# A change to a kernel

A Trainium2 kernel in Tile for eight cores. Each change is traced through the code before it is run; then its result is given, and at the end why.

## The inputs

From the reference program:

~~~python
D_MODEL = 1024
BATCH = 1
SEQ = 2048
DEPTH = 1
SSM_HEADS = 16
SSM_HEAD_DIM = 64
SSM_INNER = SSM_HEADS * SSM_HEAD_DIM
SSM_GROUPS = 4
SSM_HEADS_PER_GROUP = SSM_HEADS // SSM_GROUPS
SSM_STATE = 128
SSM_CONV = 4
SSM_CHUNK = 128
SSM_CONV_DIM = SSM_INNER + 2 * SSM_GROUPS * SSM_STATE
ATTN_HEAD_DIM = 64
ATTN_SLOTS = 8
ATTN_PATTERNS = ((128, 1), (512, 4), (2048, 16))
ATTN_GROUPS = len(ATTN_PATTERNS)
ATTN_Q_WIDTH = ATTN_GROUPS * ATTN_SLOTS * ATTN_HEAD_DIM
ATTN_KV_WIDTH = ATTN_SLOTS * ATTN_HEAD_DIM
ATTN_BLOCK = 128
SC_WIDTH = 512
SC_CONV = 3
N_BRANCH = 3
NORM_EPS = 1e-6
SPLITS = (
    SSM_INNER,
    SSM_CONV_DIM,
    SSM_HEADS,
    ATTN_Q_WIDTH,
    ATTN_KV_WIDTH,
    ATTN_KV_WIDTH,
    ATTN_KV_WIDTH,
    SC_WIDTH,
    SC_WIDTH,
    SC_WIDTH,
    SC_WIDTH,
    N_BRANCH * D_MODEL,
)
IN_WIDTH = sum(SPLITS)
SPLIT_OFFSETS = tuple(int(o) for o in np.cumsum(SPLITS)[:-1])
kernel_name = "hybrid_ssd_dilated_attn_shortconv"
def setup_float32(seed: int = 0) -> dict:
    key = jax.random.key(0)
    ks = jax.random.split(key, 16)
    def nrm(k, shape, scale):
        return jax.random.normal(k, shape, jnp.float32) * scale
    x = nrm(ks[0], (BATCH, SEQ, D_MODEL), 1.0)
    norm_pre = 1.0 + nrm(ks[1], (DEPTH, D_MODEL), 0.05)
    norm_post = 1.0 + nrm(ks[2], (DEPTH, D_MODEL), 0.05)
    w_in = nrm(ks[3], (DEPTH, D_MODEL, IN_WIDTH), D_MODEL ** -0.5)
    ssm_conv_w = nrm(ks[4], (DEPTH, SSM_CONV, SSM_CONV_DIM), SSM_CONV ** -0.5)
    ssm_conv_b = nrm(ks[5], (DEPTH, SSM_CONV_DIM), 0.01)
    dt0 = jnp.exp(jax.random.uniform(ks[6], (DEPTH, SSM_HEADS), jnp.float32,
                                     math.log(1e-3), math.log(1e-1)))
    dt_bias = dt0 + jnp.log(-jnp.expm1(-dt0))
    a_log = jnp.log(jax.random.uniform(ks[7], (DEPTH, SSM_HEADS), jnp.float32, 1.0, 16.0))
    d_skip = 1.0 + nrm(ks[8], (DEPTH, SSM_HEADS), 0.05)
    ssm_norm = 1.0 + nrm(ks[9], (DEPTH, SSM_INNER), 0.05)
    sc_conv_w = nrm(ks[10], (DEPTH, SC_CONV, SC_WIDTH), SC_CONV ** -0.5)
    p_ssm = nrm(ks[11], (DEPTH, SSM_INNER, D_MODEL), SSM_INNER ** -0.5)
    p_attn = nrm(ks[12], (DEPTH, ATTN_KV_WIDTH, D_MODEL), ATTN_KV_WIDTH ** -0.5)
    p_sc = nrm(ks[13], (DEPTH, SC_WIDTH, D_MODEL), SC_WIDTH ** -0.5)
    w_out = nrm(ks[14], (DEPTH, D_MODEL, D_MODEL), D_MODEL ** -0.5)
    return {"x": x, "norm_pre": norm_pre, "norm_post": norm_post, "w_in": w_in,
            "ssm_conv_w": ssm_conv_w, "ssm_conv_b": ssm_conv_b, "dt_bias": dt_bias,
            "a_log": a_log, "d_skip": d_skip, "ssm_norm": ssm_norm, "sc_conv_w": sc_conv_w,
            "p_ssm": p_ssm, "p_attn": p_attn, "p_sc": p_sc, "w_out": w_out}
def setup_float32(seed=0):
    import zlib
    import numpy as np
    out = dict(_drawn_inputs(seed))
    spreads = {}
    factors = {'ssm_conv_b': 6.037, 'd_skip': 9.164}
    for name, (base, spread) in spreads.items():
        noise = np.random.default_rng([zlib.crc32(name.encode()), seed]).standard_normal(out[name].shape)
        drawn = base * np.exp(spread * noise) if base else spread * noise
        out[name] = __import__('jax').numpy.asarray(drawn.astype(out[name].dtype))
    for name, factor in factors.items():
        out[name] = (out[name] * factor).astype(out[name].dtype)
    return out
def setup_inputs():
    return {k: jnp.asarray(v).astype(jnp.bfloat16) for k, v in setup_float32(0).items()}
~~~

## The kernel

This version passes the check below. Parts that the changes do not touch are left out, as marked.

~~~python
from concourse import mybir
import concourse.bass as bass
from concourse.libnrt import PhysicalAddress, get_dma_mask_from_physical, logical_to_physical_core_id
BF = mybir.dt.bfloat16
F = mybir.dt.float32
ACT = mybir.ActivationFunctionType
OP = mybir.AluOpType
AX = mybir.AxisListType
G = [list(range(8))]
NEG = -1.0e30
EPS = 1e-6
def input_shard_spec():
    return {}
def kernel(tc, ins, outs):
# ... lines 15 to 17 left out
    w_in = ins["w_in"]
    pid = nc.sync.partition_id()
    from contextlib import ExitStack
    es = ExitStack()
    with es:
        cp = es.enter_context(tc.sbuf_pool(name="const", bufs=1))
        big = es.enter_context(tc.sbuf_pool(name="big", bufs=1))
        wk = es.enter_context(tc.sbuf_pool(name="wk", bufs=1))
        ps = es.enter_context(tc.psum_pool(name="ps", bufs=1))
        def bank(tag, bufs, dt=F, cols=512):
            return ps.tile([128, cols], dt, name="ps_" + tag, tag=tag, bufs=bufs)
        bA = lambda dt=F, cols=512: bank("A", 3, dt, cols)
        bB = lambda dt=F, cols=512: bank("B", 3, dt, cols)
        bC = lambda dt=F, cols=512: bank("C", 2, dt, cols)
        def after(a, b, sync=False):
            cls = mybir.DependencyClass.Sync if sync else mybir.DependencyClass.NoSync
            tc.add_manual_dep(a.ins, b.ins.name, mybir.DependencyInfo(cls, mybir.DependencyReason.DATA), reason="order")
            return a
        prev_mm = [None]
        def chain(i):
            if prev_mm[0] is not None:
                after(i, prev_mm[0])
            prev_mm[0] = i
            return i
        def mm(*a, **k):
            return chain(nc.tensor.matmul(*a, **k))
# ... lines 44 to 55 stand in the diff
        wms = []
        def load_wm(i):
            t = big.tile([128, 8, 512], BF, name="wm", tag="wm", bufs=2)
            wms.append(t)
            return nc.sync.dma_start(out=t[:], in_=wi[:, :, 8208 + 512 * i:8208 + 512 * (i + 1)])
        bco = (pid % 2) * 512 + (pid // 2) * 128
        p128 = [0 + pid * 128, 1024 + pid * 128, 2048 + bco]
# ... lines 63 to 65 left out
        def load_w(t, gate=None):
            if t < 3:
                d = [nc.sync.dma_start(out=w1[:, :, t * 128:(t + 1) * 128], in_=wi[:, :, bass.ds(p128[t], 128)])]
            else:
                j = t - 3
                c0 = t * 128
                d = [nc.sync.dma_start(out=w1[:, :, c0:c0 + 64], in_=wi[:, :, bass.ds(lo[j] + pid * 64, 64)]),
                     nc.sync.dma_start(out=w1[:, :, c0 + 64:c0 + 128], in_=wi[:, :, bass.ds(hi[j] + pid * 64, 64)])]
            if gate is not None:
                for i in d:
# ... lines 76 to 82 stand in the diff
        nc.scalar.dma_start(out=hp[:, 0, :], in_=ins["dt_bias"][0:1, :].to_broadcast([128, 16]))
        nc.scalar.dma_start(out=hp[:, 1, :], in_=ins["a_log"][0:1, :].to_broadcast([128, 16]))
        prow = cp.tile([128, 128], BF, name="prow")
        nc.vector.memset(prow[:], 0.0)
        nc.scalar.dma_start(out=prow[8:16, :], in_=ins["ssm_norm"][0].rearrange("(k p) -> k p", p=128))
        cw = ins["ssm_conv_w"][0]
        cbias = ins["ssm_conv_b"]
        gbco = (apid % 2) * 512 + (apid // 2) * 128
        for i, o in enumerate((apid * 128, 1024 + gbco)):
            nc.scalar.dma_start(out=prow[16 + 5 * i:20 + 5 * i, :], in_=cw[:, bass.ds(o, 128)])
            nc.scalar.dma_start(out=prow[20 + 5 * i:21 + 5 * i, :], in_=cbias[:, bass.ds(o, 128)])
        nc.scalar.dma_start(out=prow[31:34, 64:128], in_=ins["sc_conv_w"][0][:, bass.ds(apid * 64, 64)])
        dsk2 = cp.tile([1, 2], BF, name="dsk2")
        nc.scalar.dma_start(out=dsk2[:], in_=ins["d_skip"][:, bass.ds(apid * 2, 2)])
        npost = cp.tile([128, 1024], BF, name="npost")
# ... lines 98 to 100 left out
        onesf = cp.tile([128, 128], F, name="onesf")
        tri = cp.tile([128, 128], F, name="tri")
        id2 = cp.tile([64, 32], BF, name="id2")
        mask1 = cp.tile([128, 256], BF, name="mask1")
        nc.vector.memset(onesf[:], 1.0)
        nc.vector.memset(onesb[:], 1.0)
        nc.gpsimd.affine_select(ident[:], onesb[:], pattern=[[1, 128]], compare_op=OP.is_equal, fill=0.0, base=0, channel_multiplier=-1)
        nc.gpsimd.affine_select(tri[:], onesf[:], pattern=[[1, 128]], compare_op=OP.is_ge, fill=0.0, base=0, channel_multiplier=-1)
        nc.vector.tensor_scalar(nident[:], ident[:], scalar1=-1.0, scalar2=None, op0=OP.mult)
        nc.vector.tensor_tensor(id2[:], in0=ident[0:64, 0:32], in1=ident[0:64, 32:64], op=OP.add)
        nc.vector.memset(mask1[:], 0.0)
        nc.gpsimd.affine_select(mask1[:, 0:128], mask1[:, 0:128], pattern=[[1, 128]], compare_op=OP.is_ge, fill=NEG, base=0, channel_multiplier=-1)
        nc.gpsimd.affine_select(mask1[:, 128:256], mask1[:, 128:256], pattern=[[-1, 128]], compare_op=OP.is_ge, fill=NEG, base=0, channel_multiplier=1)
        epsc = cp.tile([128, 3], F, name="epsc")
        nc.vector.memset(epsc[:, 0:1], EPS)
        nc.vector.memset(epsc[:, 1:2], 4 * EPS)
        nc.vector.memset(epsc[:, 2:3], 1.0)
        negh = cp.tile([128, 2], F, name="negh")
        nc.vector.memset(negh[:, 0:1], -0.5)
        nc.vector.memset(negh[:, 1:2], -1.0)
        npp = bB(BF, 1024)
# ... lines 122 to 142 stand in the diff
            tp = bA(BF, 1024)
            for k in range(8):
                tr(tp[:, k * 128:(k + 1) * 128], xn[:, k * 128:(k + 1) * 128], ident[:])
            tpv = tp[:].rearrange("p (k i t) -> p i k t", k=8, i=2)
            for i in range(2):
                hev.append(nc.vector.tensor_tensor(
                    hT[:, 2 * a + i], in0=tpv[:, i], in1=npc[:].unsqueeze(2).to_broadcast([128, 8, 64]), op=OP.mult))
        with tc.collective(replica_groups=G, shared_outs=[bigA[:, 4096 * u:4096 * (u + 1)] for u in range(4)], sems=4) as cc:
            for u in range(4):
                inc = cc.remote_dma_broadcast_einops(
                    bigA[:, 4096 * u:4096 * (u + 1)].rearrange("p (r f) -> p r f", r=8), hT[:, u].rearrange("p k t -> p (k t)"),
                    remote_sem=cc.sems[u], repeat="R p f -> S p R f")
            for u in range(4):
                cc.wait_inc(cc.sems[u], inc, acquire=[bigA[:, 4096 * u:4096 * (u + 1)]])
        pps = bB(BF, 1024)
        nc.vector.tensor_copy(prow[64:65, :].rearrange("o (h p) -> o h p", h=2), dsk2[0:1, :].unsqueeze(2).to_broadcast([1, 2, 64]))
# ... lines 159 to 178 left out
        with tc.collective(replica_groups=G, shared_outs=[plr[:]], sems=1) as cc:
            (rv,) = cc.sems
            inc = cc.remote_dma_broadcast_einops(plr[:], pl[:].rearrange("p s b a h -> p s (b a h)"), remote_sem=rv, rearrange="R p S f -> S p R f")
            trig_dt = cc.last_trigger
            cc.wait_inc(rv, inc, acquire=[plr[:]])
# ... lines 184 to 192 left out
        def merge_half(i, half, late=False):
            wm = wms[i]
            pt = bA()
            for q in range(2):
                c = half * 2 + q
                for k in range(8):
                    m = mm(pt[:, q * 256:(q + 1) * 256], wm[:, k, c * 128:(c + 1) * 128], hT[:, :, k, :], start=k == 0, stop=k == 7)
            dst = gt[:, i * 4 + half * 2:i * 4 + half * 2 + 2, :]
            pv = pt[:].rearrange("p (a b) -> p a b", a=2)
            if late:
                exps.append(after(nc.scalar.activation(dst, pv, ACT.Tanh, scale=0.5), exp_tab[0]))
            else:
                silu(dst, pv, ACT.Tanh, scale=0.5)
            return m
        m00 = merge_half(0, 0)
        m01 = merge_half(0, 1)
        for t in (XS, T4, T1, T2):
            load_w(t, m00)
        after(load_wm(1), m01, True)
# ... lines 212 to 217 stand in the diff
        def proj(t, u):
# ... lines 219 to 226 stand in the diff
        H = slice(64, 128)
        L = slice(0, 64)
        big4 = {}
        for nm in ("xs", "B", "C", "z"):
            big4[nm] = wk.tile([128, 2048], BF, name="f_" + nm, tag="f_" + nm)
# ... lines 232 to 241 stand in the diff
            for u in range(4):
                pt = proj(t, u)
                if ti == 0 and u == 0:
                    tr(pps[:, 0:128], prow[:], ident[:])
                    nc.vector.tensor_copy(pc[:], pps[:, 0:128])
                nc.scalar.copy(raw[:, 4 + 512 * u:4 + 512 * (u + 1)], pt[:])
                ca = wk.tile([128, 512], F, name="ca", tag="ca", bufs=2)
                nc.scalar.activation(ca[:], raw[:, 4 + 512 * u:4 + 512 * (u + 1)], ACT.Identity, scale=pc[:, pb + 3:pb + 4], bias=pc[:, pb + 4:pb + 5])
                for j in range(3):
                    nc.vector.scalar_tensor_tensor(ca[:], in0=raw[:, 1 + j + 512 * u:1 + j + 512 * (u + 1)], scalar=pc[:, pb + j:pb + j + 1], in1=ca[:], op0=OP.mult, op1=OP.add)
                silu(dst[:, S512(u)], ca[:])
            if ti == 0:
                with tc.collective(replica_groups=G, shared_outs=[bcd[:]], sems=1) as cc:
                    (rv,) = cc.sems
                    inc = cc.remote_dma_broadcast_einops(bcd[:], bcown[:], remote_sem=rv, repeat="R p f -> S R p f")
                    cc.wait_inc(rv, inc, acquire=[bcd[:]])
        grp = (pid // 2) * 2
        nc.sync.dma_start(out=BT[:], in_=bcd[bass.ds(grp, 1)].rearrange("o p f -> (o p) f"))
        nc.sync.dma_start(out=CT[:], in_=bcd[bass.ds(grp + 1, 1)].rearrange("o p f -> (o p) f"))
        qk = big.tile([128, 16384], BF, name="qk", tag="qk")
        qT = qk[:, 0:6144].rearrange("p (g t) -> p g t", g=3)
        kT = qk[:, 6144:8192]
        vT = qk[:, 8192:10240]
        vt = qk[:, 10240:16384].rearrange("p (b f) -> p b f", f=128)
# ... lines 266 to 272 stand in the diff
        after(nc.vector.memset(cu[H, 0:2], 0.0), hev[3])
        after(nc.vector.memset(kT[64:65, :], 1.0), hev[3])
        after(nc.gpsimd.memset(vt[:, :, 64:128], 1.0), trig_dt)
        def v8(ap):
            return ap.rearrange("p (s t) -> p s t", s=8)
        def t_unit(j, u):
            sl = S512(u)
            pt = proj(T1 + j, u)
            dst = (qT[L, 0, sl], qT[L, 1, sl], qT[L, 2, sl], kT[L, sl], vT[L, sl])[j]
# ... lines 282 to 284 left out
            if j == 3:
                nc.vector.tensor_copy(dst, pt[L, :])
            else:
                nc.scalar.copy(dst, pt[L, :])
            if j == 1:
                nc.vector.tensor_tensor(cu[H, 2 + 512 * u:2 + 512 * (u + 1)], in0=pt[H, :], in1=qT[H, 0, sl], op=OP.mult)
            elif j == 2:
                nc.vector.tensor_tensor(gss[H, sl], in0=pt[H, :], in1=gss[H, sl], op=OP.mult)
            elif j == 3:
                silu(gss[H, sl], pt[H, :])
            else:
                silu(gsa[H, sl], pt[H, :])
        dt32 = cp.tile([128, 16, 2], F, name="dt32")
        a32 = cp.tile([128, 16, 2], F, name="a32")
        ncs = cp.tile([128, 32], F, name="ncs")
        dec = cp.tile([128, 16, 2], F, name="dec")
        cdec = cp.tile([128, 32], F, name="cdec")
        cst = cp.tile([64, 128], BF, name="cst")
        plv = plr[:].rearrange("p (j s) (b a h) -> p s b a j h", s=2, b=2, a=2)
        for b, d in ((0, dt32), (1, a32)):
            dv = d[:].rearrange("p (a i j) h -> p a i j h", a=2, i=2)
# ... lines 306 to 315 stand in the diff
                c = 4 * q + i
                tr(tp[:, i * 128:(i + 1) * 128], xsT[:, c * 128:(c + 1) * 128], ident[:])
            nc.vector.tensor_tensor(
                xdt[:, 4 * q:4 * q + 4, :, :].rearrange("p c h d -> p (c h) d"), in0=tp[:, 0:512].rearrange("p (c d) -> p c d", d=64),
                in1=dt32[:, 4 * q:4 * q + 4, :].rearrange("p c h -> p (c h)").unsqueeze(2).to_broadcast([128, 8, 64]), op=OP.mult)
        def b_tr(q):
            tp = bB(BF, 1024)
# ... lines 323 to 325 left out
            nc.scalar.copy(Bt[:, 8 * q:8 * q + 8, :].rearrange("p c n -> p (c n)"), tp[:])
        v2v = vT.rearrange("p (n i r) -> p n r i", n=4, r=4)
        v3v = vT.rearrange("p (i r) -> p r i", r=16)
        def v_tr(g):
            tp = bB(BF, 1024)
            for b in range(16):
                src = (vT[L, b * 128:(b + 1) * 128], v2v[L, b // 4, b % 4, :], v3v[L, b, :])[g]
                tr(tp[:, b * 64:(b + 1) * 64], src, ident[0:64, 0:64])
            nc.scalar.copy(vt[:, g * 16:(g + 1) * 16, 0:64], tp[:].rearrange("p (b d) -> p b d", d=64))
        def short_conv(u):
            sl = S512(u)
            sa = wk.tile([128, 512], F, name="sa", tag="ca", bufs=2)
            nc.vector.tensor_scalar(sa[H, :], cu[H, 2 + 512 * u:2 + 512 * (u + 1)], scalar1=pc[H, 33:34], scalar2=None, op0=OP.mult)
            for j in range(2):
                nc.vector.scalar_tensor_tensor(sa[H, :], in0=cu[H, j + 512 * u:j + 512 * (u + 1)], scalar=pc[H, 31 + j:32 + j], in1=sa[H, :], op0=OP.mult, op1=OP.add)
            nc.gpsimd.tensor_tensor(tok(acsend, u, H), in0=v8(sa[H, :]), in1=v8(gss[H, sl]), op=OP.mult)
        q2v = qT[:, 1, :].rearrange("p (n i r) -> p n r i", n=4, r=4)
        k2v = kT.rearrange("p (m r) -> p r m", r=4)
        q2w = qT[:, 1, :].rearrange("p (m r) -> p r m", r=4)
# ... lines 345 to 356 stand in the diff
                steps.append((16 + n * 4 + r, q2v[L, n, r, :], k2v[L, r, max(0, n - 1) * 128:(n + 1) * 128], n == 0))
        for r in range(16):
            steps.append((32 + r, q3v[L, r, :], k3v[L, r, :], True))
        mstep_.append(mstep)
        def z_unit(u):
# ... lines 362 to 365 left out
        for half in range(2):
            m1l = merge_half(1, half)
        after(load_wm(3), m1l, True)
        for u in range(4):
# ... lines 370 to 380 stand in the diff
            xs_tr(u)
        csp = bB()
        a32f = a32[:].rearrange("p c h -> p (c h)")
        mm(csp[:, 0:32], tri[:], a32f, start=True, stop=True)
        mm(csp[:, 64:96], onesf[:], a32f, start=True, stop=True)
        mm(csp[0:32, 128:256], a32f, tri[:], start=True, stop=True)
        nc.vector.tensor_scalar(ncs[:], csp[:, 0:32], scalar1=-1.0, scalar2=None, op0=OP.mult)
        cstot = cp.tile([128, 32], F, name="cstot")
        nc.vector.tensor_copy(cstot[:], csp[:, 64:96])
        decf = dec[:].rearrange("p c h -> p (c h)")
        nc.vector.tensor_tensor(decf, in0=cstot[:], in1=ncs[:], op=OP.add)
        nc.vector.tensor_copy(cst[0:32, :], csp[0:32, 128:256])
# ... lines 393 to 402 stand in the diff
        wps = W2[:, 0:8192].rearrange("p (k d) -> p k d", k=8)
        wpac = W2[:, 8192:16384].rearrange("p (k d) -> p k d", k=8)
        wo = W2[:, 16384:24576].rearrange("p (k d) -> p k d", k=8)
        nc.sync.dma_start(out=wps[:], in_=ins["p_ssm"][0].rearrange("(k p) d -> p k d", p=128))
        mxb = cp.tile([128, 48], BF, name="mxb")
        R64 = slice(64, 65)
        nc.vector.tensor_scalar(mxb[:, 0:16], mx[:, 0:16], scalar1=-1.0, scalar2=None, op0=OP.mult)
        nc.vector.tensor_scalar(mxb[:, 16:32], mx[:, 16:32], scalar1=-1.0, scalar2=None, op0=OP.mult)
        nc.vector.tensor_scalar(mxb[:, 32:48], mx[:, 32:48], scalar1=-1.0, scalar2=None, op0=OP.mult)
        mtp = bB(BF, 1024)
# ... lines 413 to 424 left out
        for s in silus:
            after(lnexp, s)
        exp_tab.append(lnexp)
        def lx(i):
            exps.append(i)
            return after(i, lnexp)
        lx(nc.scalar.activation(decf, decf, ACT.Exp))
        lx(nc.scalar.activation(cdec[:], cstot[:], ACT.Exp))
        for q in range(4):
# ... lines 434 to 442 stand in the diff
                c = 4 * q + i
                mm(p[:, i * 128:(i + 1) * 128], BT[:, c * 128:(c + 1) * 128], CT[:, c * 128:(c + 1) * 128], start=True, stop=True)
            nc.scalar.copy(cb[:, 4 * q:4 * q + 4, :].rearrange("p c l -> p (c l)"), p[:])
        def u_group(q):
            up = bB()
            for i in range(4):
                c = 4 * q + i
                mm(up[:, i * 128:(i + 1) * 128], Bt[:, c, :], xdd[:, c, :, :].rearrange("p h d -> p (h d)"), start=True, stop=True)
            ub = wk.tile([128, 512], F, name="ub", tag="ub", bufs=3)
# ... lines 452 to 463 left out
        EC = {}
        yps = {}
        def ssm_a(pr):
# ... lines 467 to 471 left out
            E = wk.tile([128, 2, 2, 128], BF, name="E", tag="E", bufs=3)
            Cp = wk.tile([128, 2, 2, 128], BF, name="Cp", tag="Cp", bufs=3)
# ... lines 474 to 480 left out
            EC[pr] = (E, Cp)
        def ssm_b(pr):
            q = pr // 2
            if pr % 2 == 0:
                yps[q] = bC()
            yp = yps[q]
            E, Cp = EC[pr]
            for i in range(2):
                c = 2 * pr + i
                for h in range(2):
                    o = yp[64 * h:64 * h + 64, (c % 4) * 128:(c % 4 + 1) * 128]
                    mm(o, xdt[:, c, h, :], E[:, i, h, :], start=True, stop=c == 0)
                    if c > 0:
                        mm(o, Sb[:, c, h * 64:(h + 1) * 64], Cp[:, i, h, :], start=False, stop=True)
            if pr % 2 == 1:
                yt = wk.tile([128, 512], F, name="yt", tag="ca", bufs=2)
# ... lines 497 to 510 stand in the diff
            sx[0](nc.scalar.activation(dst, src, ACT.Exp, scale=0.125))
        def s3(q):
            sp = bB()
            for i in range(4):
                mm(sp[:, i * 128:(i + 1) * 128], k3v[K65, 4 * q + i, :], q3v[K65, 4 * q + i, :], start=True, stop=True)
            d = P3[:, 4 * q:4 * q + 4, :]
            pexp(d, sp[:].rearrange("p (a b) -> p a b", a=4))
            nc.gpsimd.affine_select(d, d, pattern=[[0, 4], [1, 128]], compare_op=OP.is_ge, fill=0.0, base=0, channel_multiplier=-1)
        def sblock(u, g):
            tiles = []
            for pr in range(2):
                sp = bB()
                Pt = Pall[g][:, u, pr]
                w = 256
                for i in range(2):
                    b = 2 * pr + i
# ... lines 527 to 552 left out
        def scores(u):
            pts[u] = (sblock(u, 0), sblock(u, 1))
# ... lines 555 to 580 left out
        def fill():
            if gates:
                i, half = gates.pop(0)
                m = merge_half(i, half, late=True)
                if half == 1 and i + 2 < 6:
                    after(load_wm(i + 2), m, True)
                if (i, half) == (3, 1):
                    after(nc.sync.dma_start(out=wpac[L], in_=ins["p_attn"][0].rearrange("(k p) d -> p k d", p=64)), m, True)
                    after(nc.sync.dma_start(out=wpac[H], in_=ins["p_sc"][0].rearrange("(k p) d -> p k d", p=64)), m, True)
        cb_group(0)
        cb_group(1)
        fill()
        cb_group(2)
        u_group(0)
        cb_group(3)
        u_group(1)
        fill()
        u_group(2)
# ... lines 599 to 628 stand in the diff
        def lx2(i):
            return after(i, lnexp2)
        sx[0] = lx2
        def gnorm(hf):
            ysq = wk.tile([128, 8, 128], BF, name="ysq", tag="mr", bufs=2)
            nc.vector.tensor_tensor(ysq[:], in0=yr[:, hf], in1=yr[:, hf], op=OP.mult)
            rsg = wk.tile([128, 4, 128], F, name="rsg", tag="ca", bufs=2)
            sp = bA()
            for g in range(4):
                for m in range(2):
                    mm(sp[:, g * 128:(g + 1) * 128], onesb[:], ysq[:, 2 * g + m, :], start=m == 0, stop=m == 1)
            rf = rsg[:].rearrange("p a b -> p (a b)")
            lx2(nc.scalar.activation(rf, sp[:], ACT.Ln, scale=1.0 / 256, bias=epsc[:, 0:1]))
            lx2(nc.scalar.activation(rf, rf, ACT.Exp, scale=-0.5))
            for k in range(8):
                nc.vector.scalar_tensor_tensor(yr[:, hf, k, :], in0=yr[:, hf, k, :], scalar=pc[:, 8 + k:9 + k], in1=rsg[:, k // 2, :], op0=OP.mult, op1=OP.mult)
        def tk(hf):
            return slice(128 * hf, 128 * hf + 128)
        def p_ssm(hf, dg):
            P0 = bA()
            for i in range(4):
                d = dg * 4 + i
                for k in range(8):
                    mm(P0[:, i * 128:(i + 1) * 128], wps[:, k, d * 128:d * 128 + 128], yr[:, hf, k, :], start=k == 0, stop=k == 7)
# ... lines 653 to 698 stand in the diff
                    phys = [logical_to_physical_core_id(arm.logical - rank + r, arm.node_id_4) for r in range(8)]
                    masks = [get_dma_mask_from_physical(p, phys[0]) for p in phys]
                    if rank:
                        dst = PhysicalAddress.from_phys(phys[0], node_id=arm.node_id_4)
                        cc.remote_dma(o[:, rank], fin, remote_sem=cc.sems[0], pid=dst.pnc, routing_id=dst.rid, dma_engine_mask=masks[rank])
# ... lines 704 to 733 stand in the diff
~~~

## The check

Each version is built for the chip and then run in the instruction-level simulator with its race detector on. The run must end, and the outputs must be finite and agree with the reference within bounds. A version can fail by a data race, a semaphore race, a deadlock, NaN or inf, wrong values, a read of memory that it has not written, or a refusal by the build. The simulator fills memory that was never written with NaN and refuses most reads of bytes that still belong to an earlier tile. Tile gives a tile its slot at its first write; tiles of one tag take their slots in the order in which the code first writes them, while other ready work may be reordered; a deadlock over slots is found when the kernel is built. The race detector takes semaphore waits and drains, with what follows from them, as order. Queue order serves between TensorE's matmuls and transposes, except in the row-tile case below; on another engine it does not order a compute instruction's write after an earlier compute instruction's read, whatever the distance. It also counts as data races, when nothing orders them, two engines on one PSUM bank and 32-partition quadrant, reads included; two matmuls from different row tiles of one tiling mode into one bank and quadrant; and two Pool instructions in which different Q7 cores both read or both write the same 16 partitions, the cores being counted from each operand's start partition. A wait on an engine's compute instruction covers its earlier compute instructions. Most reads of SBUF or PSUM bytes last written under another tensor's name are refused, padding included.

## Change 1, to the kernel above

~~~diff
--- before.py
+++ after.py
@@ -44,12 +44,14 @@
         def tr(*a):
             return chain(nc.tensor.transpose(*a))
         xt = cp.tile([128, 2, 1024], BF, name="xt")
+        wi = w_in[0].rearrange("(k p) c -> p k c", p=128)
+        wm0 = big.tile([128, 8, 512], BF, name="wm", tag="wm", bufs=2)
+        nc.scalar.dma_start(out=wm0[:, :, 0:256], in_=wi[:, :, 8208:8464])
         xv = x[0].rearrange("(q c) d -> q c d", c=512)
         for a in range(2):
             nc.sync.dma_start(out=xt[:, a, :], in_=xv[2 * a:2 * a + 2, bass.ds(pid * 64, 64), :])
         npr = cp.tile([8, 128], BF, name="npr")
         nc.scalar.dma_start(out=npr[:], in_=ins["norm_pre"][0].rearrange("(k p) -> k p", p=128))
-        wi = w_in[0].rearrange("(k p) c -> p k c", p=128)
         bigA = big.tile([128, 24576], BF, name="bigA", tag="bigA")
         w1 = bigA[:, 16384:24576].rearrange("p (k c) -> p k c", k=8)
         hall = bigA[:, 0:16384].rearrange("p (u r k t) -> p u r k t", u=4, r=8, k=8)
@@ -76,7 +78,8 @@
                     after(i, gate, True)
         wdt = cp.tile([128, 8, 16], BF, name="wdt")
         hp = cp.tile([128, 2, 16], BF, name="hp")
-        load_wm(0)
+        wms.append(wm0)
+        nc.sync.dma_start(out=wm0[:, :, 256:512], in_=wi[:, :, 8464:8720])
         nc.sync.dma_start(out=wdt[:], in_=wi[:, :, 3072:3088])
         load_w(TBC)
         apid = nc.scalar.partition_id()
@@ -122,21 +125,25 @@
         tr(npp[:, 0:8], npr[:], ident[0:8, 0:8])
         npc = cp.tile([128, 8], F, name="npc")
         nc.vector.tensor_copy(npc[:], npp[:, 0:8])
+        pairs = cp.tile([128, 128], F, name="pairs")
+        nc.gpsimd.affine_select(pairs[:], onesf[:], pattern=[[1, 128]], compare_op=OP.is_equal, fill=0.0, base=0, channel_multiplier=-1)
+        nc.vector.tensor_copy(pairs[0:64, 64:128], pairs[0:64, 0:64])
+        nc.vector.tensor_copy(pairs[64:128, 0:64], pairs[64:128, 64:128])
+        npost2 = cp.tile([128, 512], BF, name="npost2")
+        xu = cp.tile([128, 2, 512], BF, name="xu")
         maskm = cp.tile([128, 256], BF, name="maskm")
         for i, sg in enumerate((1, -1)):
             nc.gpsimd.affine_select(maskm[:, 128 * i:128 * i + 128], onesb[:], pattern=[[sg, 128]], compare_op=OP.is_ge, fill=0.0, base=0, channel_multiplier=-sg)
         nc.scalar.preload_act_table_set("natural_log_exp_and_others")
-        ss0 = cp.tile([128, 2], F, name="ss0")
+        ss0 = cp.tile([128, 4], F, name="ss0")
         rs0 = cp.tile([128, 2], F, name="rs0")
         hT = cp.tile([128, 4, 8, 64], BF, name="hT")
         hev = []
         for a in range(2):
             junk = wk.tile([128, 1024], BF, name="junk", tag="rd", bufs=2)
-            if a == 0:
-                nc.scalar.activation(junk[:], xt[:, a, :], ACT.Square, accum_out=ss0[:, a:a + 1])
-            else:
-                nc.vector.tensor_tensor_reduce(junk[:], in0=xt[:, a, :], in1=xt[:, a, :], scale=1.0, scalar=0.0, op0=OP.mult, op1=OP.add, accum_out=ss0[:, a:a + 1])
-            nc.scalar.activation(rs0[:, a:a + 1], ss0[:, a:a + 1], ACT.Ln, scale=1.0 / 1024, bias=epsc[:, 0:1])
+            nc.scalar.activation(junk[:, 0:512], xt[:, a, 0:512], ACT.Square, accum_out=ss0[:, a:a + 1])
+            nc.vector.tensor_tensor_reduce(junk[:, 512:1024], in0=xt[:, a, 512:1024], in1=xt[:, a, 512:1024], scale=1.0 / 1024, scalar=EPS, op0=OP.mult, op1=OP.add, accum_out=ss0[:, 2 + a:3 + a])
+            nc.scalar.activation(rs0[:, a:a + 1], ss0[:, a:a + 1], ACT.Ln, scale=1.0 / 1024, bias=ss0[:, 2 + a:3 + a])
             nc.scalar.activation(rs0[:, a:a + 1], rs0[:, a:a + 1], ACT.Exp, scale=-0.5)
             xn = wk.tile([128, 1024], BF, name="xn", tag="mr", bufs=2)
             nc.vector.tensor_scalar(xn[:], xt[:, a, :], scalar1=rs0[:, a:a + 1], scalar2=None, op0=OP.mult)
@@ -212,6 +219,10 @@
         for t in (T3, T5, Z):
             load_w(t, m01)
         after(nc.sync.dma_start(out=npost[:], in_=ins["norm_post"][0:1, :].to_broadcast([128, 1024])), m01, True)
+        for n in range(2):
+            rows = slice(64 * n, 64 * n + 64)
+            after(nc.sync.dma_start(out=npost2[rows], in_=ins["norm_post"][0:1, 512 * n:512 * n + 512].to_broadcast([64, 512])), m01, True)
+            after(nc.sync.dma_start(out=xu[rows], in_=xv[2:4, bass.ds(pid * 64, 64), 512 * n:512 * n + 512].rearrange("u t c -> t u c")), m01, True)
         after(load_wm(2), m01, True)
         todo = []
         mstep_ = []
@@ -219,8 +230,8 @@
             pt = bA()
             for k in range(8):
                 mm(pt[:], w1[:, k, t * 128:(t + 1) * 128], hall[:, u, :, k, :], start=k == 0, stop=k == 7)
-                if todo and k in (1, 4, 7):
-                    mstep_[0](*todo.pop(0))
+                if todo and k in (2, 6):
+                    mstep_[0](todo.pop(0), todo.pop(0))
             return pt
         def S512(u):
             return slice(512 * u, 512 * (u + 1))
@@ -232,10 +243,10 @@
         xsT, BT, CT, zT = (big4[n] for n in ("xs", "B", "C", "z"))
         raws = []
         for ti in range(2):
-            raw = wk.tile([128, 4 + 2048], BF, name="raw", tag="r", bufs=5)
+            raw = wk.tile([128, 4 + 2048], BF, name="raw", tag="r", bufs=4)
             after(nc.vector.memset(raw[:, 0:4], 0.0), hev[3])
             raws.append(raw)
-        bcown = wk.tile([128, 2048], BF, name="bcown", tag="r", bufs=5)
+        bcown = wk.tile([128, 2048], BF, name="bcown", tag="r", bufs=4)
         bcd = nc.dram_tensor("bcd", [8, 128, 2048], BF)
         pc = cp.tile([128, 128], F, name="pc")
         for ti, (t, raw, dst, pb) in enumerate(((TBC, raws[1], bcown, 21), (XS, raws[0], xsT, 16))):
@@ -266,7 +277,10 @@
         gsa = vT
         ysend = wk.tile([128, 2, 8, 128], BF, name="ysend")
         acsend = wk.tile([128, 2, 8, 128], BF, name="acsend")
+        acl = acsend[:, 1].rearrange("p s (u t) -> p (s u t)", u=2).rearrange("p (u s t) -> p u s t", u=2, s=8)
         def tok(buf, u, rows):
+            if buf is acsend and u > 1:
+                return acl[rows, u - 2]
             return buf[rows, u // 2, :, 64 * (u % 2):64 * (u % 2) + 64]
         cu = wk.tile([128, 2050], BF, name="cu", tag="cu")
         gss = wk.tile([128, 2048], BF, name="gss", tag="gss")
@@ -306,10 +320,9 @@
             for i in range(2):
                 for s in range(2):
                     nc.vector.tensor_copy(dv[64 * s:64 * s + 64, :, i], plv[64 * i:64 * i + 64, s, b])
-        xdt = wk.tile([128, 16, 2, 64], BF, name="xdt", tag="r", bufs=5)
-        xdd = wk.tile([128, 16, 2, 64], BF, name="xdd", tag="r", bufs=5)
-        Bt = wk.tile([128, 16, 128], BF, name="Bt", tag="r", bufs=5)
-        Sb = wk.tile([128, 16, 128], BF, name="Sb", tag="r", bufs=5)
+        xdt = wk.tile([128, 16, 2, 64], BF, name="xdt", tag="r", bufs=4)
+        xdd = wk.tile([128, 16, 2, 64], BF, name="xdd", tag="r", bufs=4)
+        Bt = wk.tile([128, 16, 128], BF, name="Bt", tag="r", bufs=4)
         def xs_tr(q):
             tp = bB(BF, 1024)
             for i in range(4):
@@ -345,12 +358,15 @@
         q3v = qT[:, 2, :].rearrange("p (i r) -> p r i", r=16)
         k3v = kT.rearrange("p (i r) -> p r i", r=16)
         mx = cp.tile([128, 48], F, name="mx")
-        def mstep(j, lhsT, rhs, first):
-            n = 128 if first else 256
+        def mstep(*pair):
             sp = bB()
-            mm(sp[:, 0:n], lhsT, rhs, start=True, stop=True)
-            jk = wk.tile([128, 256], BF, name="jk", tag="jk", bufs=2)
-            nc.vector.tensor_tensor_reduce(jk[:, 0:n], in0=sp[:, 0:n], in1=mask1[:, 256 - n:256], scale=1.0, scalar=NEG, op0=OP.add, op1=OP.max, accum_out=mx[:, j:j + 1])
+            for i, (j, lhsT, rhs, first) in enumerate(pair):
+                n = 128 if first else 256
+                mm(sp[:, 256 * i:256 * i + n], lhsT, rhs, start=True, stop=True)
+            for i, (j, lhsT, rhs, first) in enumerate(pair):
+                n = 128 if first else 256
+                jk = wk.tile([128, 256], BF, name="jk", tag="jk", bufs=2)
+                nc.vector.tensor_tensor_reduce(jk[:, 0:n], in0=sp[:, 256 * i:256 * i + n], in1=mask1[:, 256 - n:256], scale=1.0, scalar=NEG, op0=OP.add, op1=OP.max, accum_out=mx[:, j:j + 1])
         steps = [(n, qT[L, 0, n * 128:(n + 1) * 128], kT[L, max(0, n - 1) * 128:(n + 1) * 128], n == 0) for n in range(16)]
         for n in range(4):
             for r in range(4):
@@ -370,11 +386,11 @@
             t_unit(0, u)
         for u in range(4):
             t_unit(1, u)
-            todo += steps[4 * u:4 * u + 4]
+            todo += steps[4 * u:4 * u + 4] if u < 3 else []
+        todo += steps[12:16]
         todo += steps[16:32]
         for u in range(4):
             t_unit(2, u)
-            short_conv(u)
         todo += steps[32:48]
         for u in range(4):
             t_unit(4, u)
@@ -393,10 +409,10 @@
         nc.vector.tensor_tensor(cst[32:64, :], in0=csp[0:32, 128:256], in1=cst[0:32, :], op=OP.subtract)
         for u in range(4):
             z_unit(u)
+            short_conv(u)
             if u < 3:
                 v_tr(u)
-        while todo:
-            mstep(*todo.pop(0))
+        assert not todo
         b_tr(0)
         b_tr(1)
         W2 = big.tile([128, 24576], BF, name="W2", tag="bigA")
@@ -434,9 +450,11 @@
             nc.gpsimd.tensor_tensor(
                 xdd[:, 4 * q:4 * q + 4, :, :].rearrange("p c h d -> p (c h) d"), in0=xdt[:, 4 * q:4 * q + 4, :, :].rearrange("p c h d -> p (c h) d"),
                 in1=dec[:, 4 * q:4 * q + 4, :].rearrange("p c h -> p (c h)").unsqueeze(2).to_broadcast([128, 8, 64]), op=OP.mult)
+        Sbt = wk.tile([128, 2050], BF, name="Sb", tag="cu")
+        Sb = Sbt[:, 0:2048].rearrange("p (c n) -> p c n", c=16)
         S = cp.tile([128, 2, 64], F, name="S")
         Sf = S[:].rearrange("p h d -> p (h d)")
-        cb = wk.tile([128, 16, 128], BF, name="cb", tag="r", bufs=5)
+        cb = wk.tile([128, 16, 128], BF, name="cb", tag="r", bufs=4)
         def cb_group(q):
             p = bC()
             for i in range(4):
@@ -497,14 +515,14 @@
                 nc.vector.scalar_tensor_tensor(yt[:], in0=xsT[:, S512(q)], scalar=pc[:, 64:65], in1=yp[:], op0=OP.mult, op1=OP.add)
                 nc.vector.tensor_tensor(tok(ysend, q, slice(0, 128)), in0=v8(yt[:]), in1=v8(zT[:, S512(q)]), op=OP.mult)
         yr = wk.tile([128, 2, 8, 128], BF, name="yr", tag="yr")
-        def a2a(dst, src, hf):
-            with tc.collective(replica_groups=G, shared_outs=[dst[:, hf]], sems=1) as cc:
+        def a2a(dst, src):
+            with tc.collective(replica_groups=G, shared_outs=[dst], sems=1) as cc:
                 (rv,) = cc.sems
-                inc = cc.remote_dma_broadcast_einops(dst[:, hf], src[:, hf], remote_sem=rv, rearrange="R p S f -> S p R f")
-                cc.wait_inc(rv, inc, acquire=[dst[:, hf]])
+                inc = cc.remote_dma_broadcast_einops(dst, src, remote_sem=rv, rearrange="R p S f -> S p R f")
+                cc.wait_inc(rv, inc, acquire=[dst])
         Pall = [None, None]
         Pall_ = lambda: [big.tile([128, 4, 2, 2, 256], BF, name=f"Pall{g}", tag="wm", bufs=2) for g in range(2)]
-        P3 = wk.tile([128, 16, 128], BF, name="P3", tag="r", bufs=5)
+        P3 = wk.tile([128, 16, 128], BF, name="P3", tag="gss")
         K65 = slice(0, 65)
         sx = [lx]
         def pexp(dst, src):
@@ -599,30 +617,30 @@
         ssm_a(0)
         u_group(3)
         ssm_a(1)
-        fill()
         for pr in range(8):
             ssm_b(pr)
             if pr + 2 < 8:
                 ssm_a(pr + 2)
-            if pr < 5:
+            if pr < 6:
                 fill()
-            else:
-                if pr == 5:
-                    Pall[:] = Pall_()
-                    s3(0)
-                    s3(1)
-                elif pr == 6:
-                    s3(2)
-                    s3(3)
+            elif pr == 6:
+                Pall[:] = Pall_()
+                s3(0)
+                s3(1)
             if pr == 3:
-                a2a(yr, ysend, 0)
-        a2a(yr, ysend, 1)
-        after(nc.sync.dma_start(out=wo[:], in_=ins["w_out"][0].rearrange("(k p) d -> p k d", p=128)), prev_mm[0], True)
+                a2a(yr[:, 0], ysend[:, 0])
+        a2a(yr[:, 1], ysend[:, 1])
         gv = gt[:].rearrange("p (b d) t -> p b d t", b=3)
-        acr = wk.tile([128, 2, 8, 128], BF, name="acr", tag="f_B")
+        acb = wk.tile([128, 2048], BF, name="acb", tag="f_B")
+        acr = acb[:, 0:1024].rearrange("p (s t) -> p s t", s=8)
+        acr2 = acb[:, 1024:2048].rearrange("p (u s t) -> p u s t", u=2, s=8)
         m0all = wk.tile([128, 2, 2, 4, 128], BF, name="m0all", tag="f_C")
-        mTall = wk.tile([128, 2, 8, 128], BF, name="mTall", tag="f_xs")
-        finall = wk.tile([128, 2, 1024], BF, name="finall", tag="f_z")
+        mTb = wk.tile([128, 2048], BF, name="mTb", tag="f_xs")
+        mTall = mTb[:, 0:1024].rearrange("p (d t) -> p d t", d=8)
+        mTu = mTb[:, 1024:2048].rearrange("p (u d t) -> p u d t", u=2, d=8)
+        finb = wk.tile([128, 2048], BF, name="finb", tag="f_z")
+        finall = finb[:, 0:1024]
+        finu = finb[:, 1024:2048].rearrange("p (u c) -> p u c", u=2)
         lnexp2 = nc.scalar.preload_act_table_set("natural_log_exp_and_others")
         for e in exps:
             after(lnexp2, e)
@@ -653,46 +671,35 @@
             m = m0all[:, hf, dg]
             nc.vector.scalar_tensor_tensor(m, in0=gv[:, 0, dg * 4:dg * 4 + 4, tk(hf)], scalar=1.0, in1=P0[:].rearrange("p (a b) -> p a b", a=4), op0=OP.add, op1=OP.mult)
         def p_ac(hf, dg):
-            Pa, Pb = (bB(), bB()) if hf and dg else (bA(), bA())
+            Pa, Pb = bA(), bA()
             for i in range(4):
                 d = dg * 4 + i
                 dc = slice(d * 128, d * 128 + 128)
                 oc = slice(i * 128, i * 128 + 128)
                 for k in range(8):
-                    mm(Pa[:, oc], wpac[L, k, dc], acr[L, hf, k, :], start=k == 0, stop=k == 7)
-                    mm(Pb[:, oc], wpac[H, k, dc], acr[H, hf, k, :], start=k == 0, stop=k == 7)
+                    mm(Pa[:, oc], wpac[L, k, dc], acr[L, k, :], start=k == 0, stop=k == 7)
+                    mm(Pb[:, oc], wpac[H, k, dc], acr[H, k, :], start=k == 0, stop=k == 7)
             ds = slice(dg * 4, dg * 4 + 4)
             m = m0all[:, hf, dg]
             for b, P in ((1, Pa), (2, Pb)):
                 t = wk.tile([128, 4, 128], BF, name="m1", tag="E", bufs=3)
                 nc.vector.scalar_tensor_tensor(t[:], in0=gv[:, b, ds, tk(hf)], scalar=1.0, in1=P[:].rearrange("p (a b) -> p a b", a=4), op0=OP.add, op1=OP.mult)
-                nc.vector.tensor_tensor(mTall[:, hf, ds, :] if b == 2 else m, in0=m, in1=t[:], op=OP.add)
-        ot = [W2[:, 8192 * h:8192 * (h + 1)].rearrange("p (r d) -> p r d", r=8) for h in range(2)]
-        def w_out(hf):
-            mT = mTall[:, hf]
-            ops = [bC(), bC()]
-            for dg in range(2):
-                for n in range(2):
-                    for d in range(4 * dg, 4 * dg + 4):
-                        mm(ops[n][:], mT[:, d, :], wo[:, d, n * 512:(n + 1) * 512], start=d == 0, stop=d == 7)
-            fs = wk.tile([128, 4], F, name="fs", tag="fs", bufs=2)
-            for n in range(2):
-                jk2 = wk.tile([128, 512], BF, name="jk2", tag="E", bufs=3)
-                nc.scalar.activation(jk2[:], ops[n][:], ACT.Square, accum_out=fs[:, n:n + 1])
-            nc.vector.tensor_tensor(fs[:, 2:3], in0=fs[:, 0:1], in1=fs[:, 1:2], op=OP.add)
-            nc.vector.tensor_scalar(fs[:, 2:3], fs[:, 2:3], scalar1=1.0 / 1024, scalar2=4 * EPS, op0=OP.mult, op1=OP.add)
-            nc.gpsimd.tensor_tensor(fs[:, 3:4], in0=fs[:, 2:3], in1=negh[:, 0:1], op=OP.pow)
-            fin = finall[:, hf]
-            for n in range(2):
-                cs_ = slice(n * 512, (n + 1) * 512)
-                fo = wk.tile([128, 512], BF, name="fo", tag="Cp", bufs=3)
-                if n == 0:
-                    nc.vector.scalar_tensor_tensor(fo[:], in0=ops[n][:], scalar=fs[:, 3:4], in1=npost[:, cs_], op0=OP.mult, op1=OP.mult)
-                else:
-                    nc.scalar.activation(fo[:], ops[n][:], ACT.Identity, scale=fs[:, 3:4])
-                    nc.vector.tensor_tensor(fo[:], in0=fo[:], in1=npost[:, cs_], op=OP.mult)
-                nc.vector.tensor_tensor(fin[:, cs_], in0=fo[:], in1=xt[:, hf, cs_], op=OP.add)
-            o = ot[hf]
+                nc.vector.tensor_tensor(mTall[:, ds, :] if b == 2 else m, in0=m, in1=t[:], op=OP.add)
+        def p_acu(u):
+            Pa, Pb = (bB(), bB()) if u == 3 else (bA(), bA())
+            for d in range(8):
+                dc = slice(d * 128, d * 128 + 128)
+                oc = slice(d * 64, d * 64 + 64)
+                for k in range(8):
+                    mm(Pa[:, oc], wpac[L, k, dc], acr2[L, u - 2, k, :], start=k == 0, stop=k == 7)
+                    mm(Pb[:, oc], wpac[H, k, dc], acr2[H, u - 2, k, :], start=k == 0, stop=k == 7)
+            tu = slice(64 * u, 64 * u + 64)
+            m = m0all[:, 1].rearrange("p g d t -> p (g d) t")[:, :, 64 * (u - 2):64 * (u - 2) + 64]
+            for b, P in ((1, Pa), (2, Pb)):
+                t = wk.tile([128, 8, 64], BF, name="m1", tag="E", bufs=3)
+                nc.vector.scalar_tensor_tensor(t[:], in0=gv[:, b, :, tu], scalar=1.0, in1=P[:].rearrange("p (a b) -> p a b", a=8), op0=OP.add, op1=OP.mult)
+                nc.vector.tensor_tensor(mTu[:, u - 2] if b == 2 else m, in0=m, in1=t[:], op=OP.add)
+        def gather0(o, fin):
             with tc.collective(replica_groups=G, shared_outs=[o], sems=1, alternate_barrier_sems=True) as cc:
                 for arm in tc.SwitchCoreId([mybir.EngineType.Pool], n=256):
                     rank = arm.logical % 8
@@ -704,30 +711,80 @@
                     else:
                         cc.wait_entry_barrier(synchronizes=[o])
                         cc.wait_inc(cc.sems[0], sum(bin(m).count("1") for m in masks[1:]), acquire=[o])
-            for i in range(2):
-                q = 2 * hf + i
-                rows = slice(64 * i, 64 * i + 64)
-                nc.sync.dma_start(out=out[0, 512 * q:512 * q + 64, :], in_=fin[rows])
-                nc.sync.dma_start(out=out[0, 512 * q + 64:512 * (q + 1), :].rearrange("(r t) d -> t r d", r=7), in_=o[rows, 1:8])
+        def w_out0():
+            ops = [bC(), bC()]
+            for dg in range(2):
+                for n in range(2):
+                    for d in range(4 * dg, 4 * dg + 4):
+                        mm(ops[n][:], mTall[:, d, :], wo[:, d, n * 512:(n + 1) * 512], start=d == 0, stop=d == 7)
+            fs = wk.tile([128, 4], F, name="fs", tag="fs", bufs=3)
+            for n in range(2):
+                jk2 = wk.tile([128, 512], BF, name="jk2", tag="E", bufs=3)
+                nc.scalar.activation(jk2[:], ops[n][:], ACT.Square, accum_out=fs[:, n:n + 1])
+            nc.vector.tensor_tensor(fs[:, 2:3], in0=fs[:, 0:1], in1=fs[:, 1:2], op=OP.add)
+            nc.vector.tensor_scalar(fs[:, 2:3], fs[:, 2:3], scalar1=1.0 / 1024, scalar2=4 * EPS, op0=OP.mult, op1=OP.add)
+            nc.gpsimd.tensor_tensor(fs[:, 3:4], in0=fs[:, 2:3], in1=negh[:, 0:1], op=OP.pow)
+            for n in range(2):
+                cs_ = slice(n * 512, (n + 1) * 512)
+                fo = wk.tile([128, 512], BF, name="fo", tag="Cp", bufs=3)
+                nc.scalar.activation(fo[:], ops[n][:], ACT.Identity, scale=fs[:, 3:4])
+                nc.vector.tensor_tensor(fo[:], in0=fo[:], in1=npost[:, cs_], op=OP.mult)
+                nc.vector.tensor_tensor(finall[:, cs_], in0=fo[:], in1=xt[:, 0, cs_], op=OP.add)
+            gather0(ot0, finall)
+            with tc.If(pid == 0):
+                for i in range(2):
+                    rows = slice(64 * i, 64 * i + 64)
+                    nc.sync.dma_start(out=out[0, 512 * i:512 * i + 64, :], in_=finall[rows])
+                    nc.sync.dma_start(out=out[0, 512 * i + 64:512 * (i + 1), :].rearrange("(r t) d -> t r d", r=7), in_=ot0[rows, 1:8])
+        def w_outu(u):
+            o = bC()
+            for d in range(8):
+                for n in range(2):
+                    mm(o[64 * n:64 * n + 64, :], mTu[:, u - 2, d, :], wo[:, d, n * 512:(n + 1) * 512], start=d == 0, stop=d == 7)
+            fs = wk.tile([128, 4], F, name="fs", tag="fs", bufs=3)
+            jk2 = wk.tile([128, 512], BF, name="jk2", tag="E", bufs=3)
+            nc.scalar.activation(jk2[:], o[:], ACT.Square, accum_out=fs[:, 0:1])
+            sp = bA()
+            mm(sp[:, 0:1], pairs[:], fs[:, 0:1], start=True, stop=True)
+            nc.vector.tensor_scalar(fs[:, 2:3], sp[:, 0:1], scalar1=1.0 / 1024, scalar2=4 * EPS, op0=OP.mult, op1=OP.add)
+            nc.gpsimd.tensor_tensor(fs[:, 3:4], in0=fs[:, 2:3], in1=negh[:, 0:1], op=OP.pow)
+            fo = wk.tile([128, 512], BF, name="fo", tag="Cp", bufs=3)
+            fin = finu[:, u - 2]
+            nc.vector.scalar_tensor_tensor(fo[:], in0=o[:], scalar=fs[:, 3:4], in1=npost2[:], op0=OP.mult, op1=OP.mult)
+            nc.vector.tensor_tensor(fin, in0=fo[:], in1=xu[:, u - 2], op=OP.add)
+            gather0(otu[:, u - 2], fin)
+            with tc.If(pid == 0):
+                for n in range(2):
+                    rows = slice(64 * n, 64 * n + 64)
+                    cs_ = slice(512 * n, 512 * n + 512)
+                    nc.sync.dma_start(out=out[0, 512 * u:512 * u + 64, cs_], in_=fin[rows])
+                    nc.sync.dma_start(out=out[0, 512 * u + 64:512 * (u + 1), cs_].rearrange("(r t) d -> t r d", r=7), in_=otu[rows, u - 2, 1:8])
         scores(0)
+        s3(2)
+        s3(3)
         gnorm(0)
         scores(1)
+        p_ssm(0, 0)
         gnorm(1)
-        p_ssm(0, 0)
         p_ssm(0, 1)
+        after(nc.sync.dma_start(out=wo[:], in_=ins["w_out"][0].rearrange("(k p) d -> p k d", p=128)), prev_mm[0], True)
         pv(0)
+        scores(2)
         p_ssm(1, 0)
-        scores(2)
         pv(1)
-        a2a(acr, acsend, 0)
+        a2a(acr, acsend[:, 0])
+        scores(3)
         p_ssm(1, 1)
-        scores(3)
         pv(2)
+        a2a(acr2[:, 0], acl[:, 0])
         p_ac(0, 0)
         pv(3)
-        a2a(acr, acsend, 1)
+        a2a(acr2[:, 1], acl[:, 1])
+        ot0 = W2[:, 0:8192].rearrange("p (r d) -> p r d", r=8)
+        otu = big.tile([128, 2, 8, 512], BF, name="otu", tag="qk")
         p_ac(0, 1)
-        w_out(0)
-        p_ac(1, 0)
-        p_ac(1, 1)
-        w_out(1)
+        w_out0()
+        p_acu(2)
+        w_outu(2)
+        p_acu(3)
+        w_outu(3)
~~~

### Trace

1. The hunks in order:
   - `wm0` is created early and filled in two halves, scalar queue and sync queue (tag "wm").
   - New `pairs`, `npost2`, `xu`. `ss0` has 4 columns, and the square sum is split between ScalarE and VectorE.
   - Loads for `npost2` and `xu`.
   - `proj` calls `mstep` with two steps at k = 2 and 6.
   - Tag "r" goes from 5 to 4 slots; `Sb` moves to "cu", `P3` to "gss".
   - `tok` gets a second layout, `acl`.
   - `mstep` puts two products in one bB bank.
   - `todo` is refilled differently, `short_conv` moves to the z loop, and the drain loop becomes an assert.
   - `a2a` takes views; the fills are respaced.
   - The tail splits the second half into u = 2 and 3: `acr2`, `mTu`, `finu`, `p_acu`, `w_outu`, `otu`, with stores under `tc.If(pid == 0)`.

2. `wm0`: columns 0:256 come from 8208:8464 and 256:512 from 8464:8720. That is all 512 columns of chunk 0, and `wms.append(wm0)` precedes `load_wm(1)`, so `wms[0]` is right. It is the first "wm" tile written.

3. The norm: ScalarE writes junk 0:512 and VectorE 512:1024, which are disjoint. The reduce gives EPS + sum(x²)/1024 in `ss0[:, 2+a]`, fp32, and `Ln` takes `scale=1/1024` with that column as bias. The argument is the old mean plus EPS. A [P,1] bias pointer is legal on ScalarE, and the Vector-to-Scalar dependency is an ordinary tile dependency.

4. `pairs`: the select leaves the identity. Block (0:64, 64:128) then copies the top-left identity, and block (64:128, 0:64) the bottom-right one. So `pairs[i,j]` is 1 where i = j mod 64, and every byte is written.

5. `npost2` and `xu`: rows 64n hold columns 512n to 512n+511. `xv[2:4]` with "u t c -> t u c" gives [64, 2, 512], matching `xu[rows]`. Both n are loaded, so all 128 partitions exist before `w_outu`.

6. Does `assert not todo` hold, and does a pop ever meet an odd list? Each `proj` pops 4. `t_unit(1,0)` finds an empty list; 4 are added, and units 1, 2 and 3 each pop 4 after additions of 4 at u = 0, 1, 2. Then 4 + 16 = 20 are added; four `t_unit(2)` pop 16, leaving 4. Sixteen more make 20, four `t_unit(4)` pop 16, and z unit 0 pops the last 4. The list is empty at the assert and even throughout, all 48 steps having run. The last group, 32:48, joins after all `t_unit(2)`, so `qT[:, 2]` is complete. The place of `t_unit(3)` is not printed; no printed line moves it.

7. The paired `mstep`: step i writes columns 256i to 256i+n of one 2 KiB bank. The second `start=True` clears bits only, not data (the Trainium skill's PSUM page), and the first product is already complete in one matmul. Both operands lie at partitions 0:64, so they share one row tile. The reads take only the n columns written, and Tile orders VectorE behind TensorE by bank.

8. Tag "r" with 4 slots: the writers are raw0, raw1, bcown, xdt, xdd, Bt, cb, seven tiles. The first four fill the slots. The other three need the raws and bcown released; their readers are the conv loop and the broadcast, both finished without help from xdd, Bt or cb. No slot cycle follows. `P3` and `Sb` no longer count here.

9. `Sb` on "cu": cu's last reader is `short_conv(3)` in the z loop, and `Sbt` is created after that. The view 0:2048 fits 2050. `P3` on "gss" is 16·128 = 2048 columns; gss's last reader is also `short_conv`, and `s3(0)` comes at pr 6. `short_conv` in its new place needs all of cu and gss, filled by units 1 to 3. These reuses close by slot release.

10. `tok` for acsend with u > 1: `acsend[:, 1]` is 1024 contiguous columns, viewed as [u, s, t] = [2, 8, 64]; `v8` gives [64, 8, 64]. The writes for u = 2 and 3 cover disjoint halves. The `pv` lines that write the L half are left out; the verdict takes them as going through `tok`. `a2a(acr2[:, 0], acl[:, 0])` comes after `pv(2)`, `acl[:, 1]` after `pv(3)`, matching each piece.

11. Fills: before, 2 + 1 + 5 = 8; now 2 + 6 = 8 (pr 0 to 5). `Pall_()` comes at pr 6, after all of them, so the "wm" order still ends with the two Pall tiles. `s3(2)` and `s3(3)` run before `pv(0)`; their exponentials go through `lx2`.

12. `p_acu(2)`: `Pa` takes d·64, 8·64 = 512 columns, one bank; `Pb` is another bank, so the L and H row tiles never share one. Groups follow one another inside each bank, so a new `start` clears only the bits of finished sums. `m0all[:, 1]` viewed as [8, 128] and cut at 64(u-2) matches `tu` = 64u within the half starting at 128. `mTu[:, u-2]` is fully written.

13. `w_outu`: n = 0 writes partitions 0:64 and n = 1 writes 64:128 of one bank, interleaved over d with both groups open. Would the second `start` wipe the first? The skill's PSUM page limits the clear to the written quadrants: 0-1 against 2-3. Both have K = 128, so there is no row-tile conflict. `pairs` then adds the two half-row sums into `sp[:, 0:1]`, which holds the full-width sum for both halves. Only written `fs` columns are read.

14. Gather: `ot0` lies over `wps`, whose last readers (`p_ssm(1, 1)`) precede it. `otu` takes qk's slot after `pv(3)`; 8192 columns fit 16384. On cores other than 0 `otu` is never written, and the `tc.If(pid == 0)` keeps them from reading it; core 0 reads only indices 1:8, which ranks 1 to 7 fill. Without the condition this would be an unwritten read.

15. Three gathers now share alternating barrier semaphores. Can the third's arrivals meet the first's wait? A core reaching the third has passed the second's barrier, which needs every core to have entered the second, after the first on its Pool queue. The printed order leaves no overlap. The `If` uses sync's own `pid`, and only sync issues inside it.

16. `wo` is loaded after W2's slot is taken by `wps`, in its own columns, before `w_out0`. Space: about 3.5 KiB are added (`pairs` 512 B, `npost2` 1 KiB, `xu` 2 KiB) and one "r" slot of about 4 KiB is freed; no growth.

17. Nothing followed to a failure. The riskiest new access is the store's read of `otu`, closed by `with tc.If(pid == 0)` and the `acquire=[o]` wait; next is the interleaved accumulation in one bank, closed by the quadrants. What remains open is the build of the `If` and the hidden `pv` lines. The forecast is a pass.

Verdict before the run: it passes the check (chance of passing: 73 in 100).

### Result

The version passed the check.

## Why change 1 passed

A near version read memory that it had not written, or went out of bounds:

~~~text
concourse.bass_interp.WorkerFailure: Worker process crashed during simulation: 3 (exit code 1), 7 (exit code 1), 8 (exit code 1)
Worker 3 raised RuntimeError: Attempt to read data for sbuf tensor otu_2118 (id: 188) accessed memory that's potentially conflicting with
- qk_486 (line 272, id: 60)
(The other workers' errors are in this exception's `raised`, and on stderr.)
~~~

From that version to this one:

~~~diff
--- before.py
+++ after.py
@@ -732,8 +732,9 @@
                 nc.vector.tensor_tensor(finall[:, cs_], in0=fo[:], in1=xt[:, 0, cs_], op=OP.add)
             gather0(ot0, finall)
-            for i in range(2):
-                rows = slice(64 * i, 64 * i + 64)
-                nc.sync.dma_start(out=out[0, 512 * i:512 * i + 64, :], in_=finall[rows])
-                nc.sync.dma_start(out=out[0, 512 * i + 64:512 * (i + 1), :].rearrange("(r t) d -> t r d", r=7), in_=ot0[rows, 1:8])
+            with tc.If(pid == 0):
+                for i in range(2):
+                    rows = slice(64 * i, 64 * i + 64)
+                    nc.sync.dma_start(out=out[0, 512 * i:512 * i + 64, :], in_=finall[rows])
+                    nc.sync.dma_start(out=out[0, 512 * i + 64:512 * (i + 1), :].rearrange("(r t) d -> t r d", r=7), in_=ot0[rows, 1:8])
         def w_outu(u):
             o = bC()
@@ -753,9 +754,10 @@
             nc.vector.tensor_tensor(fin, in0=fo[:], in1=xu[:, u - 2], op=OP.add)
             gather0(otu[:, u - 2], fin)
-            for n in range(2):
-                rows = slice(64 * n, 64 * n + 64)
-                cs_ = slice(512 * n, 512 * n + 512)
-                nc.sync.dma_start(out=out[0, 512 * u:512 * u + 64, cs_], in_=fin[rows])
-                nc.sync.dma_start(out=out[0, 512 * u + 64:512 * (u + 1), cs_].rearrange("(r t) d -> t r d", r=7), in_=otu[rows, u - 2, 1:8])
+            with tc.If(pid == 0):
+                for n in range(2):
+                    rows = slice(64 * n, 64 * n + 64)
+                    cs_ = slice(512 * n, 512 * n + 512)
+                    nc.sync.dma_start(out=out[0, 512 * u:512 * u + 64, cs_], in_=fin[rows])
+                    nc.sync.dma_start(out=out[0, 512 * u + 64:512 * (u + 1), cs_].rearrange("(r t) d -> t r d", r=7), in_=otu[rows, u - 2, 1:8])
         scores(0)
         s3(2)
~~~

The place most easily broken is the store of gathered rows on cores that gather nothing. In `gather0` the arm `if rank:` only sends, `cc.remote_dma(o[:, rank], fin, ...)`; the rows land on the first core. So on ranks 1 to 7 no peer's data reaches `otu`, which takes the slot of `qk` (tag "qk").

In the near version the store loops ran on every core. Workers 3, 7 and 8 crashed; the one error printed, worker 3's, refuses a read of `otu_2118` over bytes of `qk_486`. The reader is `in_=otu[rows, u - 2, 1:8]`, the only read of `otu` in the lines that differ. The only difference is `with tc.If(pid == 0):` around the stores; with it only the first core reads, and its `wait_inc(..., acquire=[o])` makes that later read wait for the count.

The rule comes from the check's text and the message: most reads of bytes still belonging to an earlier tile are refused. `ot0` is a view of `W2`, whose bytes `wps` had written under the same tensor, which likely explains why the message names `otu` alone.

The interleaved groups in `w_outu` hold because a `start` clears only the quadrants written, as the Trainium skill's PSUM page says: 0-1 against 2-3.

On a chip. No chip run of this version is shown, and a pass in the simulator leaves that open.

The trace in hindsight. Step 14 decided it: it named the unwritten read of `otu` and the `tc.If` that closes it, and the near run bears that out.

Step 14 also says "8192 columns fit 16384"; 2·8·512 = 8192, right. Step 6 recounts to 48 steps run and an empty list; step 11 to 8 fills on each side.

Step 8's "seven tiles" is right: `raw` twice, `bcown`, `xdt`, `xdd`, `Bt` and `cb` are on tag "r" after the change. 

Step 10 rested on the left-out `pv` lines, step 6 on the unprinted place of `t_unit(3)`. The pass settles both for the simulator, with the build of the `If` that step 17 left open.

To carry over. When a gather to one core lands in a newly allocated tile, check that cores which receive nothing do not also run the code that reads it, since they would read the slot's earlier tile.
